# A change to a kernel

A Trainium2 kernel in Tile. Each change is traced through the code before it is run; then its result is given, and at the end why.

## The inputs

From the reference program:

~~~python
D_MODEL = 1024
BATCH = 1
SEQ = 2048
DEPTH = 1
D_PLE = 256
A_HEADS = 4
A_DK = 128
A_DV = 128
A_WIDTH = A_HEADS * A_DK
B_HEADS = 8
B_DH = 64
B_WIDTH = B_HEADS * B_DH
D_MIX = A_WIDTH + B_WIDTH
IN_WIDTHS = (A_WIDTH, A_WIDTH, A_HEADS * A_DV, A_HEADS * A_DV,
             B_WIDTH, B_WIDTH, B_WIDTH, B_WIDTH)
D_IN = sum(IN_WIDTHS)
CHUNK = 64
Q_BLOCK = 128
EPS = 1e-6
kernel_name = "hymba_hgrn2_stickbreaking_trunk"
_first_inputs = setup_inputs
_narrow_inputs = setup_inputs
_drawn_inputs = setup_inputs
def setup_inputs(seed: int = 0) -> dict:
    key = jax.random.key(seed)
    ks = jax.random.split(key, 14)
    f32 = jnp.float32
    nrm = lambda k, shape, s: jax.random.normal(k, shape, f32) * s
    return {
        "x": nrm(ks[0], (BATCH, SEQ, D_MODEL), 1.0),
        "p": nrm(ks[1], (DEPTH, BATCH, SEQ, D_PLE), 1.0),
        "norm_mix": 1.0 + nrm(ks[2], (DEPTH, D_MODEL), 0.02),
        "w_in": nrm(ks[3], (DEPTH, D_MODEL, D_IN), D_MODEL ** -0.5),
        "a_out_norm": 1.0 + nrm(ks[4], (DEPTH, A_HEADS * A_DV), 0.02),
        "b_out_norm": 1.0 + nrm(ks[5], (DEPTH, B_WIDTH), 0.02),
        "w_out": nrm(ks[6], (DEPTH, D_MIX, D_MODEL), 0.5 * D_MIX ** -0.5),
        "lb_logits": nrm(ks[7], (DEPTH, A_WIDTH), 0.1),
        "ple_gate_norm": 1.0 + nrm(ks[8], (DEPTH, D_MODEL), 0.02),
        "w_ple_gate": nrm(ks[9], (DEPTH, D_MODEL, D_MODEL), D_MODEL ** -0.5),
        "w_ple_proj": nrm(ks[10], (DEPTH, D_PLE, D_MODEL), D_PLE ** -0.5),
        "ple_post_norm": 1.0 + nrm(ks[11], (DEPTH, D_MODEL), 0.02),
        "final_norm": 1.0 + nrm(ks[12], (D_MODEL,), 0.02),
    }
def setup_inputs(seed=0):
    import zlib
    import numpy as np
    out = dict(_first_inputs(seed))
    spreads = {}
    factors = {}
    for name, (base, spread) in spreads.items():
        noise = np.random.default_rng([zlib.crc32(name.encode()), seed]).standard_normal(out[name].shape)
        drawn = base * np.exp(spread * noise) if base else spread * noise
        out[name] = __import__('jax').numpy.asarray(drawn.astype(out[name].dtype))
    for name, factor in factors.items():
        out[name] = (out[name] * factor).astype(out[name].dtype)
    return out
def setup_inputs(seed=0):
    out = dict(_narrow_inputs(seed))
    wider = {'norm_mix': 7.94,
     'a_out_norm': 12.0,
     'b_out_norm': 12.0,
     'ple_gate_norm': 12.0,
     'ple_post_norm': 6.91,
     'final_norm': 3.25}
    for name, times in wider.items():
        mean = out[name].mean()
        out[name] = (mean + times * (out[name] - mean)).astype(out[name].dtype)
    return out
def setup_inputs(seed=0):
    import zlib
    import numpy as np
    out = dict(_drawn_inputs(seed))
    spreads = {}
    factors = {}
    for name, (base, spread) in spreads.items():
        noise = np.random.default_rng([zlib.crc32(name.encode()), seed]).standard_normal(out[name].shape)
        drawn = base * np.exp(spread * noise) if base else spread * noise
        out[name] = __import__('jax').numpy.asarray(drawn.astype(out[name].dtype))
    for name, factor in factors.items():
        out[name] = (out[name] * factor).astype(out[name].dtype)
    return out
~~~

## The kernel

This version passes the check below.

~~~python
from contextlib import ExitStack
import concourse.bass as bass
import concourse.tile as tile
from concourse import mybir
from concourse.masks import make_identity
from concourse._compat import with_exitstack
F32 = mybir.dt.float32
F16 = mybir.dt.float16
I32 = mybir.dt.int32
I16 = mybir.dt.int16
AF = mybir.ActivationFunctionType
ALU = mybir.AluOpType
PSUM = bass.MemoryType.PSUM
DRAM = bass.MemoryType.DRAM
P = 128
D = 1024
KD = D // P
CH = 512
EPS = 1e-6
NLEV = 7
WIN = 3
WB = 320
SX, SW, SY, SQ, SK, SV, SKB, SQF, SS, SA, SH, SP = 6, 4, 1, 1, 1, 2, 8, 2, 0, 10, 0, 1
def p2(e):
    return float(2.0 ** e)
@with_exitstack
def trunk_kernel(
    ctx: ExitStack,
    tc: tile.TileContext,
    x_nat, x_t, p_t, w_in, w_out, w_gate, w_ple,
    g_mix, g_y, g_gate, lb_l, g_post, g_fin,
    out,
):
    nc = tc.nc
    S = x_nat.shape[0]
    NB = S // P
    NC = S // CH
    CB = CH // P
    W1 = WB + 1
    AX = mybir.AxisListType.X
    cst = ctx.enter_context(tc.tile_pool(name="cst", bufs=1))
    xpool = ctx.enter_context(tc.tile_pool(name="xpool", bufs=1))
    wpool = ctx.enter_context(tc.tile_pool(name="wpool", bufs=2))
    kv = ctx.enter_context(tc.tile_pool(name="kv", bufs=1))
    wk = ctx.enter_context(tc.tile_pool(name="wk", bufs=1))
    dram = ctx.enter_context(tc.tile_pool(name="dram", bufs=1, space=DRAM))
    ps_pj = ctx.enter_context(tc.tile_pool(name="ps_pj", bufs=3, space=PSUM))
    ps_a = ctx.enter_context(tc.tile_pool(name="ps_a", bufs=3, space=PSUM))
    ps_o = ctx.enter_context(tc.tile_pool(name="ps_o", bufs=1, space=PSUM))
    ps_t = ctx.enter_context(tc.tile_pool(name="ps_t", bufs=1, space=PSUM))
    BUFS = dict(jk=1, kq=2, fa=2, e0=2, e1=2, gs=3, qs0=2, qs1=2, kn=1, sc=2, y=2, kp0=1, kp1=1, qh=2, ql=2, qch=2, qcl=2,
                vh=2, vl=2,  wt=2, at=2, raw=5)
    def f32(tag, shape=(P, CH)):
        return wk.tile(list(shape), F32, name=tag + "_t", tag=tag, bufs=BUFS[tag])
    def f16(tag, shape=(P, CH)):
        return wk.tile(list(shape), F16, name=tag + "_t", tag=tag, bufs=BUFS[tag])
    def raw(name, shape=(P, CH)):
        return f32("raw", shape)
    def pa(name, shape=(P, CH)):
        return ps_a.tile(list(shape), F32, name=name, tag="a")
    def split(hi, lo, src, scale):
        nc.scalar.activation(hi, src, AF.Copy, scale=scale)
        nc.vector.scalar_tensor_tensor(lo, src, scale, hi, op0=ALU.mult, op1=ALU.subtract)
    def rsqrt(ss, n, scale, eps, post=1.0):
        v = wk.tile([P, n], F32, name="rs_v", tag=f"rs_v{n}", bufs=2)
        y = wk.tile([P, n], F32, name="rs_y", tag=f"rs_y{n}", bufs=4)
        nc.vector.tensor_scalar(v, ss, scale / post ** 2, eps / post ** 2, op0=ALU.mult, op1=ALU.add)
        nc.gpsimd.tensor_tensor(y, v, mhalf[:, 0:n], op=ALU.pow)
        return y
    def small(name, n, bufs=4):
        return wk.tile([P, n], F32, name=name, tag=name, bufs=bufs)
    ident = cst.tile([P, P], F32, name="ident")
    make_identity(nc, ident)
    ones = cst.tile([P, P], F32, name="ones")
    nc.gpsimd.memset(ones, p2(SX))
    ones16 = cst.tile([P, P], F16, name="ones16")
    nc.gpsimd.memset(ones16, p2(SQF + SKB - (SQF + 4)))
    mhalf = cst.tile([P, 8], F32, name="mhalf")
    nc.gpsimd.memset(mhalf, -0.5)
    warm = ps_t.tile([P, P], F32, name="warm", tag="t")
    for _ in range(14):
        nc.tensor.matmul(warm, ones, ones, start=True, stop=True)
    gm = cst.tile([P, KD], F32, name="gm")
    gy = cst.tile([P, KD], F32, name="gy")
    gg = cst.tile([P, KD], F32, name="gg")
    lb = cst.tile([P, 4], F32, name="lb")
    oml = cst.tile([P, 4], F32, name="oml")
    flag = cst.tile([P, 2], F32, name="flag")
    nc.gpsimd.memset(flag, 0.0)
    nc.scalar.activation(oml[:, 0:2], flag, AF.Sigmoid)
    dt_ = lambda name, shape, dt=F16: dram.tile(shape, dt, name=name)
    y_d = dt_("y_d", [S, D], F32)
    qh_d, ql_d = dt_("qh_d", [4, P, S]), dt_("ql_d", [4, P, S])
    kh_d, kl_d = dt_("kh_d", [4, P, S]), dt_("kl_d", [4, P, S])
    vh_d, vl_d = dt_("vh_d", [4, P, NB, P]), dt_("vl_d", [4, P, NB, P])
    gs_d = dt_("gs_d", [4, P, S], F32)
    class Weights:
        def __init__(self, src, gain, pool, tags):
            self.src, self.gain = src, gain
            self.h = pool.tile([P, KD, CH], F16, name="wh", tag=tags[0])
            self.l = pool.tile([P, KD, CH], F16, name="wl", tag=tags[1])
            self.r = {}
        def load(self, k, tag="raw"):
            self.r[k] = f32(tag)
            nc.sync.dma_start(self.r[k], self.src[:, k, :])
        def split(self, k):
            g = self.gain[:, k : k + 1]
            nc.scalar.activation(self.h[:, k, :], self.r[k], AF.Copy, scale=g)
            nc.vector.scalar_tensor_tensor(self.l[:, k, :], self.r[k], g, self.h[:, k, :], op0=ALU.mult, op1=ALU.subtract)
        def prepare(self, ks):
            for k in ks:
                self.load(k)
                self.split(k)
    groups = []
    for i in range(4):
        groups += [("B", i), ("A", i)]
    LAST = groups[7][1] + (4 if groups[7][0] == "B" else 0)
    order = [(g, c) for g in range(8) for c in reversed(range(NC))]
    ws = {}
    def w_new(n):
        if n < 9:
            ws[n] = Weights(w_in[n], gm, wpool, ("wh", "wl")) if n < 8 else Weights(w_out[0], gy, wpool, ("wh", "wl"))
        else:
            src, gain = {9: (w_out[1], gy), 10: (w_gate[0], gg), 11: (w_gate[1], gg)}[n]
            c = NC - 1 - (n - 9)
            tags = (f"xh{c}", f"xl{c}") if c >= 1 else (f"xe{n}h", f"xe{n}l")
            ws[n] = Weights(src, gain, xpool, tags)
    clock = [0.0]
    def mm(out_, lhsT, rhs, start, stop):
        nc.tensor.matmul(out_, lhsT, rhs, start=start, stop=stop)
        clock[0] += rhs.free_size() / 2400.0 + 0.003
    def mm3(out_, pairs):
        for n, (x_, y_) in enumerate(pairs):
            mm(out_, x_, y_, n == 0, n == len(pairs) - 1)
    def tr(out_, in_):
        nc.tensor.transpose(out_, in_, ident)
        clock[0] += 0.109
    class Task:
        def __init__(self, gen, after, early):
            self.gen, self.ready, self.unit = gen, clock[0] + after, unit[0] - early
    tasks = []
    unit = [0]
    def spawn(gen, after=0.0, early=0):
        tasks.append(Task(gen, after, early))
    def step_tasks(last):
        for t in tasks:
            if t.ready <= clock[0] and t.unit <= last:
                now, unit[0] = unit[0], t.unit
                try:
                    t.ready = clock[0] + next(t.gen)
                    t.ready = max(t.ready, clock[0])
                except StopIteration:
                    tasks.remove(t)
                unit[0] = now
                return True
        return False
    def run(stream, last):
        for _ in stream:
            while step_tasks(last):
                pass
    def drain(last):
        while [t for t in tasks if t.unit <= last]:
            if not step_tasks(last):
                clock[0] = min(t.ready for t in tasks if t.unit <= last)
    xh, xl = {}, {}
    hss = [slice(0, CH), slice(CH, D)]
    XR = (1.0 / D * p2(-2 * SX), EPS * p2(-2 * SX))
    def x_rows(c, b, hf):
        return x_nat[c * CH + b * P : c * CH + (b + 1) * P, hss[hf]]
    def x_tiles(c):
        xh[c] = xpool.tile([P, KD, CH], F16, name="xh", tag=f"xh{c}")
        xl[c] = xpool.tile([P, KD, CH], F16, name="xl", tag=f"xl{c}")
    def x_turn(c, b, hn, ln):
        for dst, src in ((xh[c], hn), (xl[c], ln)):
            nc.sync.dma_start(dst[:, :, b * P : (b + 1) * P], src, transpose=True)
    def prep_x(c):
        ss = small("ssx", CB, 2)
        hs_ = small("ssx2", 2 * CB, 2)
        for b in range(CB):
            for hf in range(2):
                xn = raw("xn")
                nc.sync.dma_start(xn, x_rows(c, b, hf))
                nc.scalar.activation(xn, xn, AF.Square, accum_out=hs_[:, 2 * b + hf : 2 * b + hf + 1])
            yield 1.0
        xt = {}
        def load_t(k):
            if k < KD and k % 2 == 0:
                pair = f32("kq", (P, 2, CH))
                nc.sync.dma_start(pair, x_t[c, :, k : k + 2, :])
                xt[k], xt[k + 1] = pair[:, 0, :], pair[:, 1, :]
        for k in range(4):
            load_t(k)
        nc.vector.tensor_reduce(ss, hs_.rearrange("p (b h) -> p b h", h=2), axis=AX, op=ALU.add)
        r = rsqrt(ss, CB, 1.0 / D, EPS)
        for b in range(CB):
            dg = wk.tile([P, P], F32, name="dg", tag="dg", bufs=2)
            nc.vector.tensor_scalar(dg, ident, r[:, b : b + 1], None, op0=ALU.mult)
            if b == 0:
                yield 3.0
                bc = pa("bc")
            nc.tensor.matmul(bc[:, b * P : (b + 1) * P], ones, dg, start=True, stop=True)
        bcs = f32("sc")
        nc.scalar.copy(bcs, bc)
        x_tiles(c)
        for k in range(KD):
            load_t(k + 4)
            xs = f32("y")
            nc.vector.tensor_tensor(xs, xt[k], bcs, op=ALU.mult)
            nc.scalar.copy(xh[c][:, k, :], xs)
            (nc.gpsimd if k % 2 else nc.vector).tensor_tensor(xl[c][:, k, :], xs, xh[c][:, k, :], op=ALU.subtract)
            yield 1.2
    def prep_first(c):
        w = ws[0]
        xs = {}
        first = f32("kq", (P, 2, CH))
        def x_load(b):
            for hf in range(2):
                xs[b, hf] = first[:, hf, :] if b == 0 else f32(("gs", "e0", "e1")[b - 1])
                nc.sync.dma_start(xs[b, hf], x_rows(c, b, hf))
        x_load(0)
        nc.sync.dma_start(gm, g_mix)
        nc.gpsimd.tensor_scalar(gm, gm, p2(SW), None, op0=ALU.mult)
        for k in range(KD):
            w.load(k, ("raw", "raw", "raw", "raw", "raw", "y", "y", "sc")[k])
            if k == 3:
                x_load(1)
        x_load(2)
        x_load(3)
        x_tiles(c)
        for b in range(CB):
            hs_ = small("ssx1", 2, 4)
            s_ = small("ss1", 1)
            for hf in range(2):
                junk = f16("wt", (P, CH))
                acc = hs_[:, hf : hf + 1]
                nc.scalar.activation(junk, xs[b, hf], AF.Square, accum_out=acc)
            nc.vector.tensor_tensor(s_, hs_[:, 0:1], hs_[:, 1:2], op=ALU.add)
            r = rsqrt(s_, 1, *XR)
            if b < 3:
                dg = wk.tile([P, P], F32, name="dg", tag="dg", bufs=2)
                nc.vector.tensor_scalar(dg, ident, r, None, op0=ALU.mult)
                for hf in range(2):
                    ps = pa("xt", (P, CB, P))
                    for j in range(CB):
                        nc.tensor.matmul(ps[:, j, :], xs[b, hf][:, j * P : (j + 1) * P], dg, start=True, stop=True)
                    ks = slice(CB * hf, CB * hf + CB)
                    split(xh[c][:, ks, b * P : (b + 1) * P], xl[c][:, ks, b * P : (b + 1) * P], ps, 1.0)
            else:
                hn, ln = f16("kq", (P, D)), f16("fa", (P, D))
                for hf in range(2):
                    split(hn[:, hss[hf]], ln[:, hss[hf]], xs[b, hf], r)
                x_turn(c, b, hn, ln)
            if b == 0:
                for k in range(KD):
                    w.split(k)
                for t, src in ((lb, lb_l), (gy, g_y), (gg, g_gate)):
                    nc.sync.dma_start(t, src)
                    if t is not lb:
                        nc.gpsimd.tensor_scalar(t, t, p2(SW), None, op0=ALU.mult)
    w_new(0)
    prep_first(NC - 1)
    sm = cst.tile([P, 4], F32, name="sm")
    tot = cst.tile([P, 4], F32, name="tot")
    nc.vector.tensor_tensor(sm, lb, lb, op=ALU.subtract)
    nc.scalar.activation(tot, sm, AF.Sigmoid, scale=-1.0)
    nc.scalar.activation(sm, sm, AF.Sigmoid)
    nc.vector.reciprocal(tot, tot)
    nc.vector.tensor_tensor(sm, sm, tot, op=ALU.mult)
    nc.vector.reciprocal(tot, sm)
    nc.vector.tensor_tensor(sm, sm, tot, op=ALU.mult)
    nc.vector.tensor_tensor(oml, sm, sm, op=ALU.subtract)
    nc.vector.tensor_scalar(oml, oml, -1.0, 1.0, op0=ALU.mult, op1=ALU.add)
    masks = cst.tile([P, NLEV, 64], F16, name="masks")
    nc.gpsimd.memset(masks, 1.0)
    for lv in range(NLEV):
        B = 1 << lv
        nb = 64 // B
        m = masks[:, lv, :] if nb == 1 else masks[:, lv, :].rearrange("p (n b) -> p n b", b=B)
        pat = lambda v: [[0, B]] if nb == 1 else [[v, nb], [0, B]]
        nc.gpsimd.affine_select(m, m, pat(-2 * B), ALU.is_ge, 0.0, base=-B, channel_multiplier=1)
        nc.gpsimd.affine_select(m, m, pat(2 * B), ALU.is_ge, 0.0, base=2 * B - 1, channel_multiplier=-1)
    reset = cst.tile([P, 2, W1], F16, name="reset")
    nc.gpsimd.memset(reset, 0.0)
    for hd in range(2):
        nc.vector.tensor_scalar(reset[:, hd, 1 : P + 1], ident, p2(SA), None, op0=ALU.mult)
    UN = p2(-SX - SW)
    def passes(w, c):
        for k in range(KD):
            for a, b in ((w.h, xh[c]), (w.h, xl[c]), (w.l, xh[c])):
                yield k, a, b
    def proj_t(w, c, cols, res, cuts=1):
        pss = [ps_pj.tile([P, CH], F32, name="pj", tag="pj") for _ in cols]
        for i in range(cuts):
            sl = slice(i * CH // cuts, (i + 1) * CH // cuts)
            for n, (k, a, b) in enumerate(passes(w, c)):
                for ps, col in zip(pss, cols):
                    mm(ps[:, sl], a[:, k, col : col + P], b[:, k, sl], n == 0, n == 3 * KD - 1)
                if n % 3 == 2:
                    yield
        res.extend(pss)
    def proj_n(w, c, half, res):
        ps = ps_pj.tile([P, 2, 256], F32, name="pj", tag="pj")
        for i in range(2):
            b0 = (half * 2 + i) * P
            for n, (k, a, b) in enumerate(passes(w, c)):
                mm(ps[:, i, :], b[:, k, b0 : b0 + P], a[:, k, 256:512], n == 0, n == 3 * KD - 1)
                if n % 6 == 5:
                    yield
        res.append(ps)
    def y_out(y, eg, c):
        dst = y_d[c * CH : (c + 1) * CH, eg * P : (eg + 1) * P]
        nc.sync.dma_start(dst.rearrange("(b p) e -> p b e", p=P), y)
    def gate_silu(gs, ps, half):
        sg = gs[:, 2 * half : 2 * half + 2, :]
        nc.scalar.activation(sg, ps[:, :, P:256], AF.Sigmoid, scale=UN)
        nc.vector.scalar_tensor_tensor(sg, ps[:, :, P:256], UN, sg, op0=ALU.mult, op1=ALU.mult)
    pending = {}
    kvt = {}
    def two_tiles(u, w, c, use):
        if u == 0:
            res = []
            yield from proj_t(w, c, [0, P], res, CB)
            for i in range(2):
                use(i, res[i])
        else:
            for i in range(2):
                res = []
                yield from proj_t(w, c, [i * P], res)
                use(i, res[0])
    def proj_A(u, g, h, c):
        w = ws[g]
        kq, f_ = f32("kq", (P, 2, CH)), f32("fa")
        k_, q_ = kq[:, 0, :], kq[:, 1, :]
        def use(i, ps):
            if i == 0:
                nc.scalar.activation(k_, ps, AF.Sigmoid, scale=-UN)
                nc.vector.tensor_scalar(k_, k_, oml[:, h : h + 1], None, op0=ALU.mult)
                nc.vector.tensor_scalar(f_, k_, -1.0, 1.0, op0=ALU.mult, op1=ALU.add)
            else:
                nc.scalar.activation(q_, ps, AF.Sigmoid, scale=UN)
                nc.vector.scalar_tensor_tensor(q_, ps, UN, q_, op0=ALU.mult, op1=ALU.mult)
        yield from two_tiles(u, w, c, use)
        vh, vl = f16("vh", (P, CB, P)), f16("vl", (P, CB, P))
        gs = f32("gs", (P, CB, P))
        for half in range(2):
            res = []
            yield from proj_n(w, c, half, res)
            s2 = slice(2 * half, 2 * half + 2)
            split(vh[:, s2, :], vl[:, s2, :], res[0][:, :, 0:P], UN * p2(SV))
            gate_silu(gs, res[0], half)
        spawn(mix_A(h, c, kq, f_, vh, vl, gs))
    def proj_B(u, g, pr, c):
        w = ws[g]
        if c == NC - 1:
            t = [kv.tile([P, KD * CH], F16, name="bkv", tag=f"bkv{i}") for i in range(3)]
            kvt["kk"] = [t[i][:, 0 : 6 * CH].rearrange("p (h s) -> p h s", h=2) for i in range(2)]
            kvt["v2"] = [t[i][:, 6 * CH :].rearrange("p (b d) -> p b d", d=P) for i in range(2)]
            kvt["v"] = [t[2][:, i * S : (i + 1) * S].rearrange("p (b d) -> p b d", d=P) for i in range(2)]
        kt = dict(kvt)
        cs = slice(c * CH, (c + 1) * CH)
        qh, ql = f16("qh"), f16("ql")
        qs = [f16(f"qs{i}") for i in range(2)]
        lo, hi = slice(0, 64), slice(64, 128)
        def use(i, ps):
            if i == 0:
                split(qh, ql, ps, UN * p2(SQ))
                for dst, src in ((qs[0][lo], qh[lo]), (qs[0][hi], ql[lo]), (qs[1][lo], ql[hi]), (qs[1][hi], qh[hi])):
                    nc.sync.dma_start(dst, src)
                nc.sync.dma_start(qh_d[pr, :, cs], qh)
                nc.sync.dma_start(ql_d[pr, :, cs], ql)
            else:
                kn = f16("kn"), f16("ql")
                split(kn[0], kn[1], ps, UN * p2(SK))
                for src, kk in zip(kn, kt["kk"]):
                    for hd, rr in enumerate((lo, hi)):
                        for part in (lo, hi):
                            nc.sync.dma_start(kk[part, hd, c % 3 * CH : (c % 3 + 1) * CH], src[rr])
                for dst, src in zip((kh_d, kl_d), kn):
                    nc.sync.dma_start(dst[pr, :, cs], src)
        yield from two_tiles(u, w, c, use)
        gs = f32("gs", (P, CB, P))
        for half in range(2):
            res = []
            yield from proj_n(w, c, half, res)
            s2 = slice(c * CB + 2 * half, c * CB + 2 * half + 2)
            split(kt["v"][0][:, s2, :], kt["v"][1][:, s2, :], res[0][:, :, 0:P], UN * p2(SV))
            gate_silu(gs, res[0], half)
        bs = slice(c * CB, (c + 1) * CB)
        for v2, v in zip(kt["v2"], kt["v"]):
            for part in (lo, hi):
                nc.sync.dma_start(v2[part, c % 2 * CB : (c % 2 + 1) * CB, :], v[lo, bs, :])
        nc.sync.dma_start(gs_d[pr, :, cs], gs.rearrange("p b d -> p (b d)"))
        if c == 0:
            nc.sync.dma_start(vh_d[pr], kt["v"][0])
            nc.sync.dma_start(vl_d[pr], kt["v"][1])
        spawn(mix_B(pr, c, qs, kt, gs))
    state = {}
    def mix_A(h, c, kq, f_, vh, vl, gs):
        k_, q_ = kq[:, 0, :], kq[:, 1, :]
        kqf = kq.rearrange("p i t -> p (i t)")
        sc = f32("sc", (P, CB, P))
        pr_ = sc.rearrange("p b t -> p (b t)")
        kp2_ = [f16(f"kp{i}", (P, 2, CH)) for i in range(2)]
        kp = [(t[:, 0, :], t[:, 1, :]) for t in kp2_]
        nc.gpsimd.memset(kp2_[0], 0.0)
        nc.gpsimd.tensor_tensor(pr_, q_, k_, op=ALU.mult)
        split(kp[1][0], kp[1][1], k_, p2(SKB))
        nc.vector.tensor_tensor(q_, q_, f_, op=ALU.mult)
        v4 = lambda t, B: t.rearrange("p (n h b) -> p n h b", h=2, b=B)
        q3 = lambda t, B: t.rearrange("p (n b) -> p n b", b=B)
        T = {0: f_}
        qc = {}
        def parts(lv):
            B = 1 << lv
            qc[lv] = f16("qch", (P, CH // 2)), f16("qcl", (P, CH // 2))
            split(q3(qc[lv][0], B), q3(qc[lv][1], B), v4(q_, B)[:, :, 0, :], p2(SQF))
            if lv > 0:
                kh, kl = kp[(lv + 1) % 2]
                split(v4(kh, B)[:, :, 1, :], v4(kl, B)[:, :, 1, :], v4(k_, B)[:, :, 1, :], p2(SKB))
        def update(lv):
            B = 1 << lv
            nb = CH // (2 * B)
            T2 = T[lv].rearrange("p (n h) -> p n h", h=2)
            act = kqf[:, B : 2 * CH - B].rearrange("p (i m b) -> p i m b", i=2, b=B)[:, :, ::2, :]
            other = T[lv].rearrange("p (n h) -> p h n", h=2).unsqueeze(3).broadcast_to([P, 2, nb, B])
            nc.vector.tensor_tensor(act, act, other, op=ALU.mult)
            T[lv + 1] = wk.tile([P, nb], F32, name="Tn", tag=f"T{lv}")
            nc.vector.tensor_tensor(T[lv + 1], T2[:, :, 0], T2[:, :, 1], op=ALU.mult)
        parts(0)
        update(0)
        prh, prl = f16("qh"), f16("ql")
        split(prh, prl, pr_, p2((SQF + 4)))
        nc.gpsimd.memset(sc, 0.0)
        yield 2.0
        for lv in range(NLEV):
            B = 1 << lv
            kh, kl = kp[(lv + 1) % 2]
            qch, qcl = qc.pop(lv)
            lps = pa("lps", (P, CB, 64))
            for b in range(CB):
                r_ = slice(b * P, (b + 1) * P)
                s2 = slice(b * 64, (b + 1) * 64)
                mm3(lps[:, b, :], [(kh[:, r_], qch[:, s2]), (kh[:, r_], qcl[:, s2]), (kl[:, r_], qch[:, s2])])
            if lv == 4:
                dps = pa("dps", (P, CB, P))
                mm3(dps, [(ones16, prh), (ones16, prl)])
                nc.vector.copy_predicated(sc, ident.bitcast(I32).unsqueeze(1).broadcast_to([P, CB, P]), dps)
            dst = sc.rearrange("p c (n h b) -> p c n h b", h=2, b=B)[:, :, :, 0, :]
            msk = masks[:, lv, :].bitcast(I16)
            if lv == 0:
                nc.vector.copy_predicated(dst[:, :, :, 0], msk.unsqueeze(1).broadcast_to([P, CB, 64]), lps)
            elif B == 64:
                nc.vector.copy_predicated(dst[:, :, 0, :], msk.unsqueeze(1).broadcast_to([P, CB, 64]), lps)
            else:
                m4 = q3(msk, B).unsqueeze(1).broadcast_to([P, CB, 64 // B, B])
                nc.vector.copy_predicated(dst, m4, lps.rearrange("p c (n b) -> p c n b", b=B))
            if lv + 1 < NLEV:
                parts(lv + 1)
                update(lv + 1)
            yield 2.4
        qh, ql = f16("qh"), f16("ql")
        split(qh, ql, q_, p2(SQF))
        scs = f16("wt", (P, 2, CB, P))
        sch, scl = scs[:, 0], scs[:, 1]
        split(sch, scl, sc, p2(SS - SQF - SKB))
        split(kp[0][0], kp[0][1], k_, p2(SKB))
        ktt = f16("at", (P, 2, CB, P))
        nc.sync.dma_start(ktt.rearrange("p l b d -> p (l b) d"), kp2_[0].rearrange("p l t -> p (l t)"), transpose=True)
        kth, ktl = ktt[:, 0], ktt[:, 1]
        yield 7.0
        sp = ps_t.tile([P, CB, P], F32, name="sp", tag="t")
        for b in reversed(range(CB)):
            mm3(sp[:, b, :], [(kth[:, b, :], vh[:, b, :]), (kth[:, b, :], vl[:, b, :]), (ktl[:, b, :], vh[:, b, :])])
        op = ps_o.tile([P, CB, P], F32, name="op", tag="o")
        first = c == NC - 1
        if first:
            state[h] = wk.tile([P, P], F32, name="st_")
        st_ = state[h]
        ss = small("ssA", CB)
        for b in reversed(range(CB)):
            r_ = slice(b * P, (b + 1) * P)
            start_ = first and b == CB - 1
            pairs = [(sch[:, b, :], vh[:, b, :]), (sch[:, b, :], vl[:, b, :]), (scl[:, b, :], vh[:, b, :])]
            if start_:
                nc.vector.tensor_copy(st_, sp[:, b, :])
            else:
                sh = wk.tile([P, P], F16, name="sh", bufs=2)
                sl = wk.tile([P, P], F16, name="sl", bufs=2)
                split(sh, sl, st_, p2(SS - SQF - SKB))
                pairs += [(qh[:, r_], sh), (qh[:, r_], sl), (ql[:, r_], sh)]
                nc.vector.scalar_tensor_tensor(st_, st_, T[NLEV][:, b : b + 1], sp[:, b, :], op0=ALU.mult, op1=ALU.add)
                yield 1.2
            mm3(op[:, b, :], pairs)
            junk = f16("jk", (P, P))
            nc.scalar.activation(junk, op[:, b, :], AF.Square, accum_out=ss[:, b : b + 1])
        r = rsqrt(ss, CB, 1.0 / P, EPS * p2(2 * (SS + SV)))
        y = f32("y", (P, CB, P))
        for b in range(CB):
            nc.vector.scalar_tensor_tensor(y[:, b, :], op[:, b, :], r[:, b : b + 1], gs[:, b, :], op0=ALU.mult, op1=ALU.mult)
        yield 5.0
        y_out(y, h, c)
        done(h, c)
    ZS = p2(-SQ - SK) / 8.0
    def mix_B(pr, c, qs, kt, gs):
        op_ = []
        left = [CB]
        def block(b):
            bg = c * CB + b
            w_ = min(WB, S - bg * P)
            n_ = (w_ + P - 1) // P
            r0 = (c % 3 * CB + b) * P
            n0 = min(w_, 3 * CH - r0)
            win = [(0, n0, r0)] + ([(n0, w_, 0)] if n0 < w_ else [])
            s1_ = slice(b * P, (b + 1) * P)
            sg, f = f32("e0", (P, 2, WB)), f32("e1", (P, 2, W1))
            wt = f16("wt", (P, 2, 5 * P))
            if n_ < WIN:
                nc.gpsimd.memset(wt, 0.0)
            nc.gpsimd.memset(f[:, :, 0:1], 0.0)
            zs = [pa("z") for _ in range(2)]
            for hd in range(2):
                z = zs[hd]
                for a0, a1, r in win:
                    for i in (1, 0):
                        mm(z[:, a0:a1], qs[hd][:, s1_], kt["kk"][i][:, hd, r : r + a1 - a0], i == 1, i == 0)
                nc.scalar.activation(f[:, hd, 1 : 1 + w_], z[:, :w_], AF.Sigmoid, scale=-ZS)
                nc.scalar.activation(sg[:, hd, :w_], z[:, :w_], AF.Sigmoid, scale=ZS)
            pr_ = f
            if w_ == WB:
                fl = lambda t: t.rearrange("p h w -> p (h w)")
                nc.vector.tensor_tensor_scan(fl(pr_), fl(f), fl(reset), 0.0, op0=ALU.mult, op1=ALU.max)
            else:
                for hd in range(2):
                    nc.vector.tensor_tensor_scan(
                        pr_[:, hd, : w_ + 1], f[:, hd, : w_ + 1], reset[:, hd, : w_ + 1], 0.0, op0=ALU.mult, op1=ALU.max)
            nc.vector.tensor_tensor(sg[:, :, :w_], sg[:, :, :w_], pr_[:, :, :w_], op=ALU.mult)
            if bg * P + WB < S:
                nc.gpsimd.tensor_tensor(flag, flag, pr_[:, :, WB], op=ALU.add)
            nc.scalar.copy(wt[:, :, :w_], sg[:, :, :w_])
            lw = min(w_, 2 * P)
            nc.gpsimd.tensor_tensor(wt[:, :, 3 * P : 3 * P + lw], sg[:, :, :lw], wt[:, :, :lw], op=ALU.subtract)
            if n_ == WIN:
                nc.gpsimd.tensor_tensor(wt[:, :, WB : 3 * P], sg[:, :, 2 * P :], wt[:, :, 2 * P : WB], op=ALU.subtract)
            at = f16("at", (P, 2, 5, P))
            nc.sync.dma_start(at.rearrange("p h j t -> p (h j) t"), wt.rearrange("p h s -> p (h s)"), transpose=True)
            yield 16.0
            if not op_:
                op_.append(ps_o.tile([P, CB, 2, 64], F32, name="op", tag="o"))
            op = op_[0]
            for hd in range(2):
                cols = slice(64 * hd, 64 * hd + 64)
                ah = at[:, hd]
                pairs = []
                for j in range(min(n_, 2)):
                    vh, vl = (t[:, bg + j, cols] for t in kt["v"])
                    pairs += [(ah[:, j, :], vh), (ah[:, j, :], vl), (ah[:, 3 + j, :], vh)]
                if n_ == WIN:
                    pairs += [(ah[:, 2, :], v2[:, (bg + 2) % (2 * CB), cols]) for v2 in kt["v2"]]
                mm3(op[:, b, hd, :], pairs)
            left[0] -= 1
            if left[0] == 0:
                spawn(finish())
        def finish():
            op = op_[0]
            sqt = f32("sc", (P, CB * 2, 64))
            op8 = op.rearrange("p b h d -> p (b h) d")
            nc.scalar.activation(sqt, op8, AF.Square)
            ss = small("ssB", CB * 2)
            nc.vector.tensor_reduce(ss, sqt, axis=AX, op=ALU.add)
            r = rsqrt(ss, CB * 2, 1.0 / 64, EPS * p2(2 * (SA + SV)))
            gr = gs.rearrange("p b (h d) -> p (b h) d", h=2)
            nc.gpsimd.tensor_tensor(gr, gr, r.unsqueeze(2).broadcast_to([P, CB * 2, 64]), op=ALU.mult)
            y = f32("y", (P, CB, P))
            nc.vector.tensor_tensor(y.rearrange("p b (h d) -> p (b h) d", h=2), op8, gr, op=ALU.mult)
            yield 7.0
            y_out(y, 4 + pr, c)
            done(4 + pr, c)
        for b in reversed(range(CB)):
            spawn(block(b))
            yield 6.0
    def done(eg, c):
        if (eg, c) == (LAST, NC - 1):
            y_load(0)
    yt = {}
    def y_load(n):
        c, b = NC - 1 - n // CB, CB - 1 - n % CB
        rows = slice((c * CB + b) * P, (c * CB + b + 1) * P)
        t = kv.tile([P, KD * CH], F16, name="yn", tag=f"bkv{n % 2}")
        yf = t[:, 0 : 2 * D].bitcast(F32)
        nc.sync.dma_start(yf, y_d[rows, :])
        if n == 0:
            yt["t"] = kv.tile([P, 4, KD, P], F16, name="fy", tag="bkv2")
        yt[n] = [yt["t"][:, n % 2 * 2 + i] for i in range(2)]
        hl = [t[:, (2 + i) * D : (3 + i) * D] for i in range(2)]
        for hs in hss:
            split(hl[0][:, hs], hl[1][:, hs], yf[:, hs], p2(SY))
        for i in range(2):
            nc.sync.dma_start(yt[n][i], hl[i], transpose=True)
    def nat_proj(pool, tag, lh, ll, nk, w, res, cuts=((0, CH),)):
        for half in range(2):
            for c0, c1 in cuts if half else ((0, CH),):
                ps = pool.tile([P, c1 - c0], F32, name="np", tag=tag)
                n = 0
                for k in range(nk):
                    wh_, wl_ = w(half, k)
                    for a, bb in ((lh(k), wh_), (lh(k), wl_), (ll(k), wh_)):
                        mm(ps, a, bb[:, c0:c1], n == 0, n == 3 * nk - 1)
                        n += 1
                    yield
                res.append(ps)
    def row_rsqrt(srcs, scale, eps, post=1.0):
        s2, s_ = small("ss2", 2), small("ss1", 1)
        for half in range(2):
            junk = f16(f"kp{half}", (P, CH))
            nc.scalar.activation(junk, srcs[half], AF.Square, accum_out=s2[:, half : half + 1])
        nc.vector.tensor_tensor(s_, s2[:, 0:1], s2[:, 1:2], op=ALU.add)
        return rsqrt(s_, 1, scale, eps, post)
    def final_out(st, yh, yl, ph, pl, rows):
        xn = []
        for half in range(2):
            xn.append(raw("xn_f"))
            nc.sync.dma_start(xn[half], x_nat[rows, hss[half]])
        ops_ = []
        yield from nat_proj(ps_pj, "pj", yh, yl, KD, lambda half, k: (ws[8 + half].h[:, k, :], ws[8 + half].l[:, k, :]), ops_)
        h = st["h"] = []
        for half in range(2):
            h.append(f32(f"e{half}"))
            nc.vector.scalar_tensor_tensor(h[half], ops_[half], p2(-SY - SW), xn[half], op0=ALU.mult, op1=ALU.add)
        st["rg"] = row_rsqrt(h, 1.0 / D, EPS, post=p2(-SH - SW))
        pps = []
        yield from nat_proj(ps_a, "a", ph, pl, 2, lambda half, k: (wph[:, k, hss[half]], wpl[:, k, hss[half]]), pps)
        rp = row_rsqrt(pps, 1.0 / D, EPS * p2(2 * (SP + SW)))
        pe = f32("kq", (P, 2, CH))
        st["pe"] = [pe[:, half, :] for half in range(2)]
        for half in range(2):
            nc.vector.scalar_tensor_tensor(st["pe"][half], pps[half], rp, gpost[:, hss[half]], op0=ALU.mult, op1=ALU.mult)
    def final_tr(st):
        hn = [f16(t, (P, D)) for t in ("fa", "gs")]
        for half in range(2):
            split(hn[0][:, hss[half]], hn[1][:, hss[half]], st["h"][half], p2(SH))
        st["ht"] = [f16(t, (P, KD, P)) for t in ("at", "wt")]
        for t, h_ in zip(st["ht"], hn):
            nc.sync.dma_start(t, h_, transpose=True)
    def final_gate(st, rows, last=False):
        ht, h, pe = st["ht"], st["h"], st["pe"]
        gps = []
        cuts = ((0, CH - 128), (CH - 128, CH)) if last else ((0, CH),)
        yield from nat_proj(ps_a, "a", lambda k: ht[0][:, k, :], lambda k: ht[1][:, k, :], KD,
                            lambda half, k: (ws[10 + half].h[:, k, :], ws[10 + half].l[:, k, :]), gps, cuts)
        pieces = [(0, 0, CH)] + [(1, c0, c1) for c0, c1 in cuts]
        ss, s_ = small(f"ssg{len(pieces)}", len(pieces), 2), small("ss1", 1)
        gts = [f32("sc") for _ in range(2)]
        for n, (half, c0, c1) in enumerate(pieces):
            cs = slice(c0, c1)
            gt, p_, h_ = gts[half][:, cs], pe[half][:, cs], h[half][:, cs]
            nc.scalar.activation(gt, gps[n], AF.Sigmoid, scale=st["rg"])
            (nc.vector if last else nc.gpsimd).tensor_tensor(p_, gt, p_, op=ALU.mult)
            nc.vector.tensor_tensor(h_, h_, p_, op=ALU.add)
            junk = f16(f"kp{half}", (P, CH))
            nc.scalar.activation(junk[:, cs], h_, AF.Square, accum_out=ss[:, n : n + 1])
        if last:
            nc.vector.tensor_reduce(s_, ss, axis=AX, op=ALU.add)
        else:
            nc.vector.tensor_tensor(s_, ss[:, 0:1], ss[:, 1:2], op=ALU.add)
        rf = rsqrt(s_, 1, 1.0 / D, EPS)
        for half in range(2):
            ot = f32("y")
            if last:
                nc.gpsimd.tensor_tensor(h[half], h[half], gfin[:, hss[half]], op=ALU.mult)
            if last and half:
                nc.scalar.activation(ot, h[half], AF.Copy, scale=rf)
            elif last:
                nc.vector.tensor_scalar(ot, h[half], rf, None, op0=ALU.mult)
            else:
                nc.vector.scalar_tensor_tensor(ot, h[half], rf, gfin[:, hss[half]], op0=ALU.mult, op1=ALU.mult)
            (nc.scalar if last and half else nc.sync).dma_start(out[rows, hss[half]], ot)
    def p_parts(src, w):
        parts = []
        for k in range(2):
            ptr, hi, lo = raw("ptr", (P, w)), f16("qs0", (P, w)), f16("qs1", (P, w))
            nc.sync.dma_start(ptr, src(k))
            split(hi, lo, ptr, p2(SP))
            parts.append((hi, lo))
        return parts
    def prepare_task(n):
        w = ws[n]
        w.load(0)
        w.load(1)
        for k in range(KD):
            if k + 2 < KD:
                w.load(k + 2)
            w.split(k)
            yield 2.0
    late = {}
    def late_weights():
        gw = wpool.tile([P, 2, D], F32, name="gw", tag="wh")
        nc.sync.dma_start(gw[:, 0, :], g_post.broadcast_to([P, D]))
        nc.sync.dma_start(gw[:, 1, :], g_fin.broadcast_to([P, D]))
        wp = wpool.tile([P, 2, 2, D], F16, name="wp", tag="wl")
        for k in range(2):
            for hf in range(2):
                hs = slice(hf * CH, (hf + 1) * CH)
                wpr = raw("wpr")
                nc.sync.dma_start(wpr, w_ple[:, k, hs])
                split(wp[:, 0, k, hs], wp[:, 1, k, hs], wpr, p2(SW))
        return gw[:, 0, :], gw[:, 1, :], wp[:, 0], wp[:, 1]
    def weight_piece(n, ks):
        for k in ks:
            ws[n].load(k)
            yield 2.5
            ws[n].split(k)
    for u, (g, c) in enumerate(order):
        i0 = NC - 1 - c
        if c == NC - 1:
            w_new(g + 1)
        for n in ([c - 1, c - 2] if u == 0 else [c - 2]):
            if g == 0 and n >= 0:
                spawn(prep_x(n), 0.0 if n == c - 1 else 12.0, 1)
        spawn(weight_piece(g + 1, range(KD * i0 // NC, KD * (i0 + 1) // NC)), 3.0, 1)
        kind, i = groups[g]
        unit[0] = u + 1
        run((proj_A if kind == "A" else proj_B)(u, g, i, c), u)
        drain(u - 1)
        if g == 7 and i0 < 3 and c > 0:
            w_new(9 + i0)
            spawn(prepare_task(9 + i0), 0.5, 1)
    for n in range(9, 12):
        if n not in ws:
            w_new(n)
            for _ in prepare_task(n):
                pass
    drain(len(order))
    gpost, gfin, wph, wpl = late_weights()
    prev = None
    for c in reversed(range(NC)):
        pp = p_parts(lambda k: p_t[c, :, k, :], CH)
        for b in reversed(range(CB)):
            sl = slice(b * P, (b + 1) * P)
            rows = slice((c * CB + b) * P, (c * CB + b + 1) * P)
            st = {}
            n = (NC - 1 - c) * CB + CB - 1 - b
            if n + 1 < NB:
                y_load(n + 1)
            yh, yl = yt[n]
            run(final_out(st, lambda k: yh[:, k, :], lambda k: yl[:, k, :],
                          lambda k: pp[k][0][:, sl], lambda k: pp[k][1][:, sl], rows), -1)
            if prev is not None:
                run(final_gate(*prev), -1)
            final_tr(st)
            prev = (st, rows)
    drain(99)
    run(final_gate(*prev, last=True), -1)
    def final_block(yh, yl, ph, pl, rows):
        st = {}
        for _ in final_out(st, yh, yl, ph, pl, rows):
            pass
        final_tr(st)
        for _ in final_gate(st, rows):
            pass
    ind = small("ind", 2, 1)
    nc.vector.tensor_scalar(ind, flag, 0.0, None, op0=ALU.is_gt)
    fps = ps_t.tile([1, 2], F32, name="fps", tag="t")
    nc.tensor.matmul(fps, ones[:, 0:1], ind, start=True, stop=True)
    fsum = small("fsum", 1, 1)
    nc.vector.tensor_reduce(fsum[0:1], fps, axis=AX, op=ALU.add)
    fint = wk.tile([1, 1], I32, name="fint")
    nc.vector.tensor_scalar(fint, fsum[0:1], 0.0, None, op0=ALU.is_gt)
    far = nc.values_load(fint[0:1, 0:1], min_val=0, max_val=1)
    def full_rows(rs, gkv, gyt, cc, bb):
        r0 = cc * CH + bb * P
        rows = bass.ds(r0, P)
        yh, yl = gyt[:, :, 0:P], gyt[:, :, P : 2 * P]
        ya = f32("sc")
        nc.sync.dma_start(ya, y_d[rows, 0 : 4 * P])
        yp = [f16(f"kp{i}") for i in range(2)]
        split(yp[0], yp[1], ya, p2(SY))
        for t, p_ in zip((yh, yl), yp):
            nc.sync.dma_start(t[:, 0:4, :], p_, transpose=True)
        nc.vector.memset(rs, 0.0)
        nc.vector.tensor_copy(rs[:, rows], ident)
        for pr in range(4):
            q = [f16(t, (P, P)) for t in ("vh", "vl")]
            kk = [gkv[0][:, i * S : (i + 1) * S] for i in range(2)]
            vv = [gkv[1][:, i * S : (i + 1) * S].rearrange("p (b c) -> p b c", c=P) for i in range(2)]
            gsb = f32("gs", (P, P))
            for t, src in zip(q, (qh_d, ql_d)):
                nc.sync.dma_start(t, src[pr, :, rows])
            for t, src in zip(kk + vv, (kh_d, kl_d, vh_d, vl_d)):
                nc.sync.dma_start(t, src[pr])
            nc.sync.dma_start(gsb, gs_d[pr, :, rows])
            op = ps_o.tile([P, 2, 64], F32, name="gop", tag="o")
            for hd in range(2):
                rr = slice(64 * hd, 64 * hd + 64)
                carry = None
                for m in range(NC):
                    ms = slice(m * CH, (m + 1) * CH)
                    z = pa("gz")
                    for n, (a, b2_) in enumerate(((q[0], kk[0]), (q[0], kk[1]), (q[1], kk[0]))):
                        nc.tensor.matmul(z, a[rr, :], b2_[rr, ms], start=n == 0, stop=n == 2)
                    f, sg = f32("fa"), f32("kq")
                    nc.scalar.activation(f, z, AF.Sigmoid, scale=-ZS)
                    nc.scalar.activation(sg, z, AF.Sigmoid, scale=ZS)
                    new = f32("e1", (P, CH + 1))
                    if m == 0:
                        nc.vector.memset(new[:, 0:1], 0.0)
                    else:
                        nc.vector.tensor_copy(new[:, 0:1], carry[:, CH : CH + 1])
                    carry = new
                    nc.vector.tensor_tensor_scan(carry[:, 1:], f, rs[:, ms], carry[:, 0:1], op0=ALU.mult, op1=ALU.max)
                    nc.vector.tensor_tensor(sg, sg, carry[:, 0:CH], op=ALU.mult)
                    at = pa("gat", (P, CB, P))
                    for j in range(CB):
                        nc.tensor.transpose(at[:, j, :], sg[:, j * P : (j + 1) * P], ident)
                    ath, atl = f16("kp0", (P, CB, P)), f16("kp1", (P, CB, P))
                    split(ath, atl, at, p2(SA))
                    for j in range(CB):
                        s_ = m * CB + j
                        vs = [v[:, s_, rr] for v in vv]
                        for n, (a, b2_) in enumerate(((ath, vs[0]), (ath, vs[1]), (atl, vs[0]))):
                            nc.tensor.matmul(op[:, hd, :], a[:, j, :], b2_, start=s_ == 0 and n == 0, stop=s_ == NB - 1 and n == 2)
            sq_ = f32("sc", (P, 2, 64))
            nc.scalar.activation(sq_, op, AF.Square)
            ss = small("gss", 2, 1)
            nc.vector.tensor_reduce(ss, sq_, axis=AX, op=ALU.add)
            r = rsqrt(ss, 2, 1.0 / 64, EPS * p2(2 * (SA + SV)))
            y = f32("y", (P, 2, 64))
            for hd in range(2):
                nc.vector.scalar_tensor_tensor(y[:, hd, :], op[:, hd, :], r[:, hd : hd + 1], gsb[:, 64 * hd : 64 * hd + 64],
                                               op0=ALU.mult, op1=ALU.mult)
            tp = ps_t.tile([P, P], F32, name="gtp", tag="t")
            nc.tensor.transpose(tp, y.rearrange("p h d -> p (h d)"), ident)
            split(yh[:, 4 + pr, :], yl[:, 4 + pr, :], tp, p2(SY))
        pp = p_parts(lambda k: p_t[bass.ds(cc, 1), :, k, bass.ds(bb * P, P)].rearrange("o p t -> (o p) t"), P)
        final_block(lambda k: yh[:, k, :], lambda k: yl[:, k, :], lambda k: pp[k][0], lambda k: pp[k][1], rows)
    with tc.If(far > 0):
        rs = xpool.tile([P, S], F32, name="rs", tag="xl0")
        gyt = xpool.tile([P, KD, CH], F16, name="gyt", tag="xh0")
        gkv = [kv.tile([P, KD * CH], F16, name="gkv", tag=f"bkv{i}") for i in range(2)]
        with tc.For_i(0, NC, 1) as cc:
            with tc.For_i(0, CB, 1) as bb:
                full_rows(rs, gkv, gyt, cc, bb)
def lay_out(x, p, norm_mix, w_in, a_out_norm, b_out_norm, w_out, lb_logits,
            ple_gate_norm, w_ple_gate, w_ple_proj, ple_post_norm, final_norm):
    import numpy as np
    c_ = np.ascontiguousarray
    S = x.shape[1]
    xr = x[0][::-1]
    pr = p[0, 0][::-1]
    tt = lambda a: c_(a.reshape(S // CH, CH, -1, P).transpose(0, 3, 2, 1))
    wt = lambda w: c_(w.reshape(-1, P, w.shape[1]).transpose(1, 0, 2))
    col = lambda g: c_(g.reshape(-1, P).T)
    w = w_in[0]
    aq, af, ai, ag, bq, bk, bv, bg = (w[:, i * 512 : (i + 1) * 512] for i in range(8))
    gr = []
    for i in range(4):
        s = slice(i * P, (i + 1) * P)
        for parts in ((bq, bk, bv, bg), (af, aq, ai, ag)):
            gr.append(np.stack([wt(m[:, s]) for m in parts], axis=2).reshape(P, KD, CH))
    hv = lambda w: c_(np.stack([wt(w[:, :CH]), wt(w[:, CH:])]))
    return {
        "x_nat": c_(xr), "x_t": tt(xr), "p_t": tt(pr), "w_in": c_(np.stack(gr)),
        "w_out": hv(w_out[0]), "w_gate": hv(w_ple_gate[0]), "w_ple": wt(w_ple_proj[0]),
        "g_mix": col(norm_mix[0]), "g_y": col(np.concatenate([a_out_norm[0], b_out_norm[0]])),
        "g_gate": col(ple_gate_norm[0]), "lb_l": col(lb_logits[0]),
        "g_post": c_(ple_post_norm[0][None, :]), "g_fin": c_(final_norm[None, :]),
    }
def kernel(**inputs):
    import numpy as np
    import concourse.bacc as bacc
    from concourse.bass_utils import run_bass_kernel_spmd
    arrays = lay_out(**{n: np.asarray(a) for n, a in inputs.items()})
    nc = bacc.Bacc("TRN2", target_bir_lowering=False, num_devices=1)
    args = [nc.dram_tensor(n, a.shape, mybir.dt.from_np(a.dtype), kind="ExternalInput").ap() for n, a in arrays.items()]
    S = arrays["x_nat"].shape[0]
    args.append(nc.dram_tensor("out", (S, D), F32, kind="ExternalOutput").ap())
    with tile.TileContext(nc, schedule_with_timeline_sim=True) as tc:
        trunk_kernel(tc, *args)
    r = run_bass_kernel_spmd(nc, [arrays], core_ids=[0])
    return np.ascontiguousarray(r.results[0]["out"][::-1])[None]
~~~

## The check

Each version is built for the chip and then run in the instruction-level simulator with its race detector on. The run must end, and the outputs must be finite and agree with the reference within bounds. A version can fail by a data race, a semaphore race, a deadlock, NaN or inf, wrong values, a read of memory that it has not written, or a refusal by the build. The simulator fills memory that was never written with NaN and refuses most reads of bytes that still belong to an earlier tile. Tile gives a tile its slot at its first write; tiles of one tag take their slots in the order in which the code first writes them, while other ready work may be reordered; a deadlock over slots is found when the kernel is built. The race detector takes semaphore waits and drains, with what follows from them, as order. Queue order serves between TensorE's matmuls and transposes, except in the row-tile case below; on another engine it does not order a compute instruction's write after an earlier compute instruction's read, whatever the distance. It also counts as data races, when nothing orders them, two engines on one PSUM bank and 32-partition quadrant, reads included; two matmuls from different row tiles of one tiling mode into one bank and quadrant; and two Pool instructions in which different Q7 cores both read or both write the same 16 partitions, the cores being counted from each operand's start partition. A wait on an engine's compute instruction covers its earlier compute instructions. Most reads of SBUF or PSUM bytes last written under another tensor's name are refused, padding included.

## Change 1, to the kernel above

~~~diff
--- before.py
+++ after.py
@@ -21,6 +21,8 @@
 WIN = 3
 WB = 320
 SX, SW, SY, SQ, SK, SV, SKB, SQF, SS, SA, SH, SP = 6, 4, 1, 1, 1, 2, 8, 2, 0, 10, 0, 1
+SL = (SKB + SQF) // 2
+SR = SKB - SL
 def p2(e):
     return float(2.0 ** e)
 @with_exitstack
@@ -48,7 +50,7 @@
     ps_a = ctx.enter_context(tc.tile_pool(name="ps_a", bufs=3, space=PSUM))
     ps_o = ctx.enter_context(tc.tile_pool(name="ps_o", bufs=1, space=PSUM))
     ps_t = ctx.enter_context(tc.tile_pool(name="ps_t", bufs=1, space=PSUM))
-    BUFS = dict(jk=1, kq=2, fa=2, e0=2, e1=2, gs=3, qs0=2, qs1=2, kn=1, sc=2, y=2, kp0=1, kp1=1, qh=2, ql=2, qch=2, qcl=2,
+    BUFS = dict(jk=1, kq=2, fa=2, e0=2, e1=2, gs=3, qs0=2, qs1=2, kn=1, sc=2, y=2, kp0=1, kp1=1, qh=2, ql=2,
                 vh=2, vl=2,  wt=2, at=2, raw=5)
     def f32(tag, shape=(P, CH)):
         return wk.tile(list(shape), F32, name=tag + "_t", tag=tag, bufs=BUFS[tag])
@@ -334,11 +336,11 @@
         def use(i, ps):
             if i == 0:
                 nc.scalar.activation(k_, ps, AF.Sigmoid, scale=-UN)
-                nc.vector.tensor_scalar(k_, k_, oml[:, h : h + 1], None, op0=ALU.mult)
-                nc.vector.tensor_scalar(f_, k_, -1.0, 1.0, op0=ALU.mult, op1=ALU.add)
+                nc.vector.tensor_scalar(k_, k_, oml[:, h : h + 1], p2(SR), op0=ALU.mult, op1=ALU.mult)
+                nc.vector.tensor_scalar(f_, k_, -p2(-SR), 1.0, op0=ALU.mult, op1=ALU.add)
             else:
                 nc.scalar.activation(q_, ps, AF.Sigmoid, scale=UN)
-                nc.vector.scalar_tensor_tensor(q_, ps, UN, q_, op0=ALU.mult, op1=ALU.mult)
+                nc.vector.scalar_tensor_tensor(q_, ps, UN * p2(-SR), q_, op0=ALU.mult, op1=ALU.mult)
         yield from two_tiles(u, w, c, use)
         vh, vl = f16("vh", (P, CB, P)), f16("vl", (P, CB, P))
         gs = f32("gs", (P, CB, P))
@@ -395,35 +397,33 @@
             nc.sync.dma_start(vl_d[pr], kt["v"][1])
         spawn(mix_B(pr, c, qs, kt, gs))
     state = {}
+    first_A = [True]
     def mix_A(h, c, kq, f_, vh, vl, gs):
         k_, q_ = kq[:, 0, :], kq[:, 1, :]
         kqf = kq.rearrange("p i t -> p (i t)")
         sc = f32("sc", (P, CB, P))
         pr_ = sc.rearrange("p b t -> p (b t)")
-        kp2_ = [f16(f"kp{i}", (P, 2, CH)) for i in range(2)]
-        kp = [(t[:, 0, :], t[:, 1, :]) for t in kp2_]
-        nc.gpsimd.memset(kp2_[0], 0.0)
+        lvt = [f16(f"kp{i}", (P, 2, 2, CH)) for i in range(2)]
+        if first_A:
+            for t in lvt:
+                nc.gpsimd.memset(t, 0.0)
+            first_A.clear()
         nc.gpsimd.tensor_tensor(pr_, q_, k_, op=ALU.mult)
-        split(kp[1][0], kp[1][1], k_, p2(SKB))
         nc.vector.tensor_tensor(q_, q_, f_, op=ALU.mult)
-        v4 = lambda t, B: t.rearrange("p (n h b) -> p n h b", h=2, b=B)
         q3 = lambda t, B: t.rearrange("p (n b) -> p n b", b=B)
         T = {0: f_}
-        qc = {}
+        def act(t, B):
+            return t[:, B : 2 * CH - B].rearrange("p (i m b) -> p i m b", i=2, b=B)[:, :, ::2, :]
         def parts(lv):
             B = 1 << lv
-            qc[lv] = f16("qch", (P, CH // 2)), f16("qcl", (P, CH // 2))
-            split(q3(qc[lv][0], B), q3(qc[lv][1], B), v4(q_, B)[:, :, 0, :], p2(SQF))
-            if lv > 0:
-                kh, kl = kp[(lv + 1) % 2]
-                split(v4(kh, B)[:, :, 1, :], v4(kl, B)[:, :, 1, :], v4(k_, B)[:, :, 1, :], p2(SKB))
+            hl = [lvt[lv % 2][:, i].rearrange("p i t -> p (i t)") for i in range(2)]
+            split(act(hl[0], B), act(hl[1], B), act(kqf, B), p2(SL))
         def update(lv):
             B = 1 << lv
             nb = CH // (2 * B)
             T2 = T[lv].rearrange("p (n h) -> p n h", h=2)
-            act = kqf[:, B : 2 * CH - B].rearrange("p (i m b) -> p i m b", i=2, b=B)[:, :, ::2, :]
             other = T[lv].rearrange("p (n h) -> p h n", h=2).unsqueeze(3).broadcast_to([P, 2, nb, B])
-            nc.vector.tensor_tensor(act, act, other, op=ALU.mult)
+            nc.vector.tensor_tensor(act(kqf, B), act(kqf, B), other, op=ALU.mult)
             T[lv + 1] = wk.tile([P, nb], F32, name="Tn", tag=f"T{lv}")
             nc.vector.tensor_tensor(T[lv + 1], T2[:, :, 0], T2[:, :, 1], op=ALU.mult)
         parts(0)
@@ -434,13 +434,12 @@
         yield 2.0
         for lv in range(NLEV):
             B = 1 << lv
-            kh, kl = kp[(lv + 1) % 2]
-            qch, qcl = qc.pop(lv)
+            kh, kl, qh, ql = (lvt[lv % 2][:, i, j, :] for j in range(2) for i in range(2))
+            early = lambda t, r_: t[:, r_].rearrange("p (n h b) -> p n h b", h=2, b=B)[:, :, 0, :]
             lps = pa("lps", (P, CB, 64))
             for b in range(CB):
                 r_ = slice(b * P, (b + 1) * P)
-                s2 = slice(b * 64, (b + 1) * 64)
-                mm3(lps[:, b, :], [(kh[:, r_], qch[:, s2]), (kh[:, r_], qcl[:, s2]), (kl[:, r_], qch[:, s2])])
+                mm3(lps[:, b, :], [(kh[:, r_], early(qh, r_)), (kh[:, r_], early(ql, r_)), (kl[:, r_], early(qh, r_))])
             if lv == 4:
                 dps = pa("dps", (P, CB, P))
                 mm3(dps, [(ones16, prh), (ones16, prl)])
@@ -459,13 +458,14 @@
                 update(lv + 1)
             yield 2.4
         qh, ql = f16("qh"), f16("ql")
-        split(qh, ql, q_, p2(SQF))
+        split(qh, ql, q_, p2(SQF + SR))
         scs = f16("wt", (P, 2, CB, P))
         sch, scl = scs[:, 0], scs[:, 1]
         split(sch, scl, sc, p2(SS - SQF - SKB))
-        split(kp[0][0], kp[0][1], k_, p2(SKB))
+        kf = f16("wt", (P, 2, CH))
+        split(kf[:, 0], kf[:, 1], k_, p2(SKB - SR))
         ktt = f16("at", (P, 2, CB, P))
-        nc.sync.dma_start(ktt.rearrange("p l b d -> p (l b) d"), kp2_[0].rearrange("p l t -> p (l t)"), transpose=True)
+        nc.sync.dma_start(ktt.rearrange("p l b d -> p (l b) d"), kf.rearrange("p l t -> p (l t)"), transpose=True)
         kth, ktl = ktt[:, 0], ktt[:, 1]
         yield 7.0
         sp = ps_t.tile([P, CB, P], F32, name="sp", tag="t")
~~~

### Trace

1. The hunks, in order.
   - Constants: SL = (8+2)//2 = 5 and SR = 8-5 = 3.
   - `BUFS`: tags `qch` and `qcl` go.
   - `proj_A`: k_ gains a factor 2^3, q_ a factor 2^-3, and f_ undoes the k factor.
   - `mix_A` head: `kp0` and `kp1` become [P,2,2,512] F16 tiles `lvt`. A list `first_A` guards their memset. The full split of k_ into kp[1] goes.
   - `parts` and `update`: one split through a shared `act` view writes the late blocks of k and the early blocks of q.
   - Level loop: operands come from `lvt[lv % 2]`, with q read through `early`.
   - Tail: q split at SQF+SR, k split into a new `wt` tile `kf`, and the transpose reads `kf`.

2. Scales. Level operands: k is 2^3·k times 2^5, so 2^8 = SKB. q is 2^-3·q times 2^5, so 2^2 = SQF. The product `pr_` cancels to the old value. f_ = 1 - 2^-3·(2^3·k) is unchanged. Tail: q at 2^(2+3)·2^-3 = 2^2, k at 2^(8-3)·2^3 = 2^8. All match the old scales, the factors are exact powers of two, and k at up to 256 fits F16.

3. View `act(t, B)`. It takes elements B to 1024-B, splits them into i=2 runs of 512-B, and keeps every second block. For B=1 the i=0 run starts at 1 and gives k positions 1, 3, ..., 511; the i=1 run starts at 512 and gives q positions 0, 2, ..., 510. For B=64, i=0 starts at 64 with 7 blocks and keeps 4: 64, 192, 320, 448; i=1 starts at 512 and keeps q 0, 128, 256, 384. These are late k and early q, as wanted.

4. Unpacking. The generator runs j outside and i inside, so the order is [0,0], [1,0], [0,1], [1,1]: kh, kl, qh, ql. `hl[i]` flattens `lvt[..][:, i]` into k then q, which agrees. `early` picks h=0 blocks, 64 columns per 128-row block in (n b) order, the order `lps` and the masks expect. The moving operand has at most two free dims and steps on one partition row, so it is legal.

5. Space. `kp0` and `kp1` go from 2048 to 4096 B each, +4096; `qch` and `qcl` free 4·512 = 2048. Net +2048. Does it fit?
   - cst: ident 512, ones 512, ones16 256, nine small tiles 288, masks 896, reset 1312, giving 3776.
   - xpool: 8·8192 = 65536. wpool: 4·8192 = 32768. kv: 3·8192 = 24576.
   - wk large tags: jk 256, kq 8192, fa 4096, e0 5120, e1 5184, gs 6144, qs0 and qs1 4096, kn 1024, sc 4096, y 4096, kp 8192, qh/ql/vh/vl 8192, wt 5120, at 5120, raw 10240, giving 79168.
   - wk small tags: dg 1024, st_ 512, T0 to T6 2048, sh and sl 1024, rs_v and rs_y 768, about 32 slots of 32 B or 1024, giving 6400.
   - Total 3776+65536+32768+24576+85568 = 212224, against about 208 KiB. About 600 B remain. The Trainium skill's SBUF page gives the 208 KiB only as approximate, so the fit is close but holds on this count.

6. Slots of `wt`. `scs` and `kf` now both take one. `kf` frees once the transpose into `ktt` is done; `scs` is held until the `op` matmuls, as before. Can a mix_B block starve while mix_A waits for the single "o" bank? One `wt` slot still circulates through `kf`'s release, which needs only an `at` slot. No cycle follows from these lines.

7. Who writes what the stationary operand reads? The read is `(kh[:, r_], early(qh, r_))`, all 128 columns of a block. For lv=0, `parts(0)` writes only odd k columns of `lvt[0]`. The even columns must come from elsewhere. In the old code, kp[1] was covered by `split(kp[1][0], kp[1][1], k_, p2(SKB))` and kp[0] by `nc.gpsimd.memset(kp2_[0], 0.0)`, both in every call.

8. First mix_A call. `if first_A:` holds, since the list is `[True]`. Both tiles get `nc.gpsimd.memset(t, 0.0)`, 2·2·512 elements each, before `parts`. `first_A.clear()` empties the list. Every column read at lv 0 to 6 has been written under these two tiles. This call is clean.

9. Second mix_A call (same head, next chunk; groups run B,A,B,A with four chunks each, so 16 calls in all). `lvt = [f16(f"kp{i}", (P, 2, 2, CH)) for i in range(2)]` runs again and makes two new tiles; it does not return the earlier ones. With one buffer per tag they get the same bytes once the earlier tiles are released. `if first_A:` is now false, so no memset is issued. The first write into `lvt[0]` is the hi half of `split(act(hl[0], 1), ...)`: odd k columns and even q columns only.

10. The lv=0 matmul for b=0 then loads kh[:, 0:128]. Columns 0, 2, ..., 126 were last written by the memset or a split under the first call's tile. For lv=1, `lvt[1]` holds only k columns 2, 3, 6, 7, ...; columns 0, 1, 4, 5 are equally foreign.

11. Would the values matter? The masks confine `copy_predicated` to late-key rows, and stale old values are finite, so the arithmetic would come out right on bare memory. The change evidently relies on slot contents persisting. The check, however, refuses a read of bytes that still belong to an earlier tile, masked later or not.

12. Could both tiles count as one, since each has `name=tag + "_t"`? Each `wk.tile` call is a separate allocation with its own release and slot wait; the shared tag shares only the storage. Whether the builder makes equal names unique is not printed, so this stays a residue of doubt. No other write in the second call covers the missing columns: `kf` now takes the final k split, under another tag.

13. Remaining places. `act(kqf, B)` in `update` is the old expression. `kf` is fully written by its split before its transpose. `qh` and `ql` are rebound to fresh `qh`/`ql` tag tiles after the loop, before the `op` matmuls use them.

14. Weighing. Scale, indices and slots hold, and space is narrow but fits. The certain event, on any schedule, is the second mix_A's first level matmul reading even k columns never written in its own `lvt` tile. The forecast is a refused read of an earlier tile's bytes, with equal tile names as the only way it might pass.

Verdict before the run: it reads memory that it has not written, or goes out of bounds (chance of passing: 14 in 100).

### Result

The version was refused by the build.

~~~text
AssertionError: scalar_tensor_tensor: in0 lowers to [[1024, 128], [510, 2], [4, 128], [1, 2]], which has 3 free dimensions of more than one element; the compiler back end takes at most two besides the partition dimension (contiguous dimensions merge: slice or rearrange the operand so that they do, or issue one scalar_tensor_tensor per outer index) (the compiler back end: "ScalarTensorTensor instruction requires 2D or 3D inputs")
  line 152, in step_tasks: t.ready = clock[0] + next(t.gen)
  line 457, in mix_A: parts(lv + 1)
  line 420, in parts: split(act(hl[0], B), act(hl[1], B), act(kqf, B), p2(SL))
  line 65, in split: nc.vector.scalar_tensor_tensor(lo, src, scale, hi, op0=ALU.mult, op1=ALU.subtract)
~~~

## Trying a fix

The message refuses `in0` of `scalar_tensor_tensor`, the `act(kqf, B)` view, from `parts(lv + 1)`. Its `[4, 128], [1, 2]` mean B=2, so lv=1; the `i` step is (1024-4)/2 = 510. At B=1 the last dimension has one element, so `parts(0)` passed; every later level has three free dimensions. The change's joint `split` set this off. `tensor_tensor` already takes that view, and the `activation` before it got through. A repair must issue the subtraction once per `i`; doing it in `parts` leaves the shared `split` and the joint ScalarE write alone. No other `split` call has this shape. Steps 9 and 10 name a second fault, still present: new `lvt` tiles without a memset. Creating the pair once keeps the change's single clearing.

~~~diff
--- before.py
+++ after.py
@@ -398,5 +398,5 @@
         spawn(mix_B(pr, c, qs, kt, gs))
     state = {}
-    first_A = [True]
+    lvt = []
     def mix_A(h, c, kq, f_, vh, vl, gs):
         k_, q_ = kq[:, 0, :], kq[:, 1, :]
@@ -404,9 +404,8 @@
         sc = f32("sc", (P, CB, P))
         pr_ = sc.rearrange("p b t -> p (b t)")
-        lvt = [f16(f"kp{i}", (P, 2, 2, CH)) for i in range(2)]
-        if first_A:
+        if not lvt:
+            lvt.extend([f16(f"kp{i}", (P, 2, 2, CH)) for i in range(2)])
             for t in lvt:
                 nc.gpsimd.memset(t, 0.0)
-            first_A.clear()
         nc.gpsimd.tensor_tensor(pr_, q_, k_, op=ALU.mult)
         nc.vector.tensor_tensor(q_, q_, f_, op=ALU.mult)
@@ -418,5 +417,8 @@
             B = 1 << lv
             hl = [lvt[lv % 2][:, i].rearrange("p i t -> p (i t)") for i in range(2)]
-            split(act(hl[0], B), act(hl[1], B), act(kqf, B), p2(SL))
+            hi, lo, src = act(hl[0], B), act(hl[1], B), act(kqf, B)
+            nc.scalar.activation(hi, src, AF.Copy, scale=p2(SL))
+            for i in range(2):
+                nc.vector.scalar_tensor_tensor(lo[:, i], src[:, i], p2(SL), hi[:, i], op0=ALU.mult, op1=ALU.subtract)
         def update(lv):
             B = 1 << lv
~~~

Each subtraction now has at most two free dimensions, and every `lvt` column is written under the one tile that all calls share. `drain` finishes one `mix_A` before the next starts, so calls do not interleave; old finite key columns fall to masked rows. The final phase's `kp0` and `kp1` tiles come after the last use. Main risks: step 5's 212224 bytes against about 208 KiB, and the doubled demand on `wt`. Neither looks fatal. Chance of passing: 82 in 100.

The patched version passed the check.

The run confirms that both printed subtractions per level are accepted and that the version with one `lvt` pair passes; the patched version was not run on a chip. The patch cures the refused operand. It gives up the joint VectorE subtraction, also at lv=0, where B=1 needed no cut; the joint ScalarE write and the single clearing stay. No run tested the `lvt` hunk alone, so its need is not proven. No other place needs mending.

Two sentences of the try do not hold. Issuing the subtraction once per `i` is one repair, not the only one: for `scalar_tensor_tensor` it is enough that the operand comes down to two free dimensions. Nor does `drain` finish one `mix_A` before the next starts. A `mix_A` spawned in unit u carries the number u+1, and the next unit ends with `drain(u)`, which leaves it; in the unit after that, `run` may step its rest beside the next `mix_A`. The shared `lvt` pair needs less: the level loop of one call must be issued before `parts(0)` of the next. Here only the `clock` and the delays that `mix_A` yields space the two apart; no line enforces it, so changed delays would call for a new check of this.

## Why change 1 failed

The deciding rule comes from the message: for `scalar_tensor_tensor` the compiler back end takes at most two free dimensions of more than one element, counted after contiguous ones merge.

Before the change, `split` in `parts` took k and q separately through `v4`, with one half picked, which left n and b only. The joint view that adds i was used in `update` alone, by `tensor_tensor`.

On a chip. The build refuses this version, so no program exists and nothing reaches a chip.

The trace in hindsight. Step 3 enumerated the elements of `act(t, B)` and found the right positions, but never counted the dimensions left for `split(act(hl[0], B), act(hl[1], B), act(kqf, B), p2(SL))`. Step 13 cleared `act(kqf, B)` in `update` as the old expression, but the new use sits under another instruction. Step 4 counted free dimensions for the matmul's moving operand only. The contrast with the former `v4` operands was visible in the diff.

Step 8 called the first `mix_A` call clean, yet the build stops there, at `parts(1)`.

Steps 9 to 11 named a second fault: fresh `lvt` tiles per call with the memset only once. No run shows it, since the build ended earlier and the patched version allocates the two tiles once and keeps them in `lvt`. Step 14 called that read the certain event on any schedule, and the verdict named it; the refusal came from the operand's dimensions instead.

To carry over. When a change gives an existing strided view to a different vector instruction, count the free dimensions that stay unmerged at each level's block size, and check them for that instruction; `tensor_tensor` accepting the view does not show that `scalar_tensor_tensor` will.
